# A change to a kernel

A Trainium2 kernel in raw Bass. Each change is traced through the code before it is run; then its result is given, and at the end why.

## The inputs

From the reference program:

~~~python
D_MODEL = 1024
BATCH = 1
SEQ = 512
DEPTH = 1
DEC_BATCH = 1
DEC_SEQ = 64
PAST_LEN = 1024
CHUNK = 64
N_META = 16
POOL_W = D_MODEL // 2
POOL_WINDOWS = (2, 4, 8, 16)
N_POOL_GROUPS = len(POOL_WINDOWS)
POOL_GC = POOL_W // N_POOL_GROUPS
POOL_STATE = max(POOL_WINDOWS) - 1
SB_HEADS = 8
SB_HEAD_DIM = 64
ATTN_W = SB_HEADS * SB_HEAD_DIM
QBLOCK = 128
D_FF = 4 * D_MODEL
IN_W = POOL_W + 3 * ATTN_W + 2 * D_MODEL
LN_EPS = 1e-5
ALPHA = (2.0 * DEPTH) ** 0.25
BETA_INIT = (8.0 * DEPTH) ** -0.25
SB_SCALE = SB_HEAD_DIM ** -0.5
kernel_name = "hybrid_pool_stickbreak_streaming_step"
_drawn_inputs = setup_inputs
def setup_inputs(seed: int = 0) -> dict:
    key = jax.random.key(seed)
    ks = jax.random.split(key, 24)
    def nrm(k, shape, scale):
        return jax.random.normal(k, shape, jnp.float32) * scale
    return {
        "x_prompt": nrm(ks[0], (BATCH, SEQ, D_MODEL), 1.0),
        "x_sample": nrm(ks[1], (DEC_BATCH, DEC_SEQ, D_MODEL), 1.0),
        "cache_k": nrm(ks[2], (DEPTH, DEC_BATCH, PAST_LEN, SB_HEADS, SB_HEAD_DIM), 1.0),
        "cache_v": nrm(ks[3], (DEPTH, DEC_BATCH, PAST_LEN, SB_HEADS, SB_HEAD_DIM), 1.0),
        "state_pool": nrm(ks[4], (DEPTH, DEC_BATCH, POOL_STATE, POOL_W), 1.0),
        "meta": nrm(ks[5], (N_META, D_MODEL), 1.0),
        "ln_in_g": 1.0 + nrm(ks[6], (D_MODEL,), 0.05),
        "ln_in_b": nrm(ks[7], (D_MODEL,), 0.02),
        "w_in": nrm(ks[8], (DEPTH, D_MODEL, IN_W), D_MODEL ** -0.5),
        "b_in": nrm(ks[9], (DEPTH, IN_W), 0.02),
        "w_pool_grp": nrm(ks[10], (DEPTH, N_POOL_GROUPS, POOL_GC, POOL_GC), POOL_GC ** -0.5),
        "pool_scale": 1.0 + nrm(ks[11], (DEPTH, POOL_W), 0.1),
        "w_br_pool": nrm(ks[12], (DEPTH, POOL_W, D_MODEL), POOL_W ** -0.5 * BETA_INIT),
        "w_br_attn": nrm(ks[13], (DEPTH, ATTN_W, D_MODEL), ATTN_W ** -0.5 * BETA_INIT),
        "w_out": nrm(ks[14], (DEPTH, D_MODEL, D_MODEL), D_MODEL ** -0.5 * BETA_INIT),
        "b_out": nrm(ks[15], (DEPTH, D_MODEL), 0.02),
        "ln1_g": 1.0 + nrm(ks[16], (DEPTH, D_MODEL), 0.05),
        "ln1_b": nrm(ks[17], (DEPTH, D_MODEL), 0.02),
        "w_mlp1": nrm(ks[18], (DEPTH, D_MODEL, D_FF), D_MODEL ** -0.5 * BETA_INIT),
        "b_mlp1": nrm(ks[19], (DEPTH, D_FF), 0.02),
        "w_mlp2": nrm(ks[20], (DEPTH, D_FF, D_MODEL), D_FF ** -0.5 * BETA_INIT),
        "b_mlp2": nrm(ks[21], (DEPTH, D_MODEL), 0.02),
        "ln2_g": 1.0 + nrm(ks[22], (DEPTH, D_MODEL), 0.05),
        "ln2_b": nrm(ks[23], (DEPTH, D_MODEL), 0.02),
    }
def setup_inputs(seed=0):
    import zlib
    import numpy as np
    out = dict(_drawn_inputs(seed))
    spreads = {}
    factors = {'cache_k': 8.0,
     'cache_v': 3.957,
     'state_pool': 4.142,
     'ln_in_b': 2.737,
     'pool_scale': 3.919,
     'b_out': 3.435,
     'ln1_b': 2.84,
     'b_mlp1': 6.828,
     'b_mlp2': 3.356,
     'ln2_b': 2.912}
    for name, (base, spread) in spreads.items():
        noise = np.random.default_rng([zlib.crc32(name.encode()), seed]).standard_normal(out[name].shape)
        drawn = base * np.exp(spread * noise) if base else spread * noise
        out[name] = __import__('jax').numpy.asarray(drawn.astype(out[name].dtype))
    for name, factor in factors.items():
        out[name] = (out[name] * factor).astype(out[name].dtype)
    return out
~~~

## The kernel

This version passes the check below. Parts that the changes do not touch are left out, as marked.

~~~python
from contextlib import ExitStack
import concourse.bass as bass
from concourse import mybir
F32 = mybir.dt.float32
F32R = mybir.dt.float32r
BF16 = mybir.dt.bfloat16
ALU = mybir.AluOpType
ACT = mybir.ActivationFunctionType
P = 128
D_MODEL, META, SEQ, DEC, PAST = 1024, 16, 512, 64, 1024
HEADS, HD = 8, 64
ATTN_W, POOL_W, D_FF = HEADS * HD, 512, 4096
POOL_WINDOWS = (2, 4, 8, 16)
STATE = max(POOL_WINDOWS) - 1
T = META + SEQ + DEC
TA = SEQ + DEC
HT, HA = T // 2, TA // 2
KC = D_MODEL // P
PAIRS = HEADS // 2
ALPHA = 2.0 ** 0.25
SB_SCALE = HD ** -0.5
LN_EPS = 1e-5
NEG = -1.0e30
BANK = 512
EXP_AND_LN, SIGMOIDS = 6, 2
UNIT = KC * P
U_K, U_Q, U_V, U_U, U_GATE, U_BR, U_OUT = 0, 4, 8, 12, 16, 32, 40
U_MLP1, U_MLP2 = (48, 80), (64, 96)
UNITS = 112
RAW, SPLIT = 4, 2
N_K, N_Q, N_U, N_GATE, N_BR, N_OUT = 0, 4, 8, 12, 28, 36
N_MLP1, N_MLP2 = (44, 68), (60, 84)
FH = D_FF // P // 2
V_BIN, V_PSCALE, V_BOUT = 0, 32, 36
V_LNIN_G, V_LNIN_B, V_LN1_G, V_LN1_B, V_LN2_G, V_LN2_B = 44, 52, 60, 68, 76, 84
V_B1, V_B2, V_COUNT = 92, 124, 132
C_U, C_Q, C_K, C_GATE = 0, 4, 8, 16
# ... lines 38 to 59 left out
LAG = 4
SHIFT_AFTER = ((), (), (0,), (1, 2), (3, 4), (5,))
# ... lines 62 to 64 left out
    at = 0
# ... lines 66 to 69 left out
def encoder_step(nc, x, wstream, vecs_d, bv_d, kc_d, vc_d, state_d, wpool_d, y_out, k_out, v_out, s_out):
    with ExitStack() as ctx:
        base = 16512
        def sb(name, shape, dt, at):
            return nc.alloc_sbuf_tensor_at(name, [P] + shape, dt, offset=base + 4 * at)
        def sem(name):
            return ctx.enter_context(nc.semaphore(name))
        raw = sb("raw", [RAW, UNIT], F32, 0)
        whi = sb("whi", [SPLIT, UNIT], F32R, 4096)
        wlo = sb("wlo", [SPLIT, UNIT], F32R, 6144)
        h_hi = sb("h_hi", [KC, T], F32R, 8192)
        h_lo = sb("h_lo", [KC, T], F32R, 12928)
# ... lines 82 to 92 left out
        b1_now = sb("b1_now", [4], F32, 19224)
        wpool = sb("wpool", [4, P], F32, 19232)
        A0 = 19744
# ... lines 96 to 109 left out
        inv_d = sb("inv_d", [P], F32, A0 + 32832)
        pool_hi = sb("pool_hi", [4, TA], F32R, A0 + 9216)
        pool_lo = sb("pool_lo", [4, TA], F32R, A0 + 11520)
        mix_hi = sb("mix_hi", [KC, TA], F32R, A0 + 13824)
        mix_lo = sb("mix_lo", [KC, TA], F32R, A0 + 23360)
        br_a = sb("br_a", [2, HA], F32, A0 + 29000)
# ... lines 116 to 123 stand in the diff
        small = ctx.enter_context(nc.psum_tensor("small", [P, BANK], F32))
        zf = z[:, :, :].rearrange("p b n -> p (b n)")
        vecs_in, bv_in, wpool_in = sem("vecs_in"), sem("bv_in"), sem("wpool_in")
        kc_in, vc_in, state_in = sem("kc_in"), sem("vc_in"), sem("state_in")
        x_in = [[sem(f"x_in{h}_{k}") for k in range(KC // 2)] for h in range(2)]
        unit_in = [sem(f"unit_in{s}") for s in range(RAW)]
        hi_split, lo_split = sem("hi_split"), sem("lo_split")
        half_done, unit_done = sem("half_done"), sem("unit_done")
        bank_free = [sem("bank_free0"), sem("bank_free1")]
# ... lines 133 to 138 left out
        sphi_done, splo_done, run_done, tri_done, w_done, pv_done = (
            sem("sphi_done"), sem("splo_done"), sem("run_done"), sem("tri_done"), sem("w_done"), sem("pv_done"))
        attn_hi_done, attn_lo_done = sem("attn_hi_done"), sem("attn_lo_done")
        win_done, ust_done, pooled = sem("win_done"), sem("ust_done"), sem("pooled")
        pool_mm, pool_scaled, pool_hi_done, pool_lo_done = (
            sem("pool_mm"), sem("pool_scaled"), sem("pool_hi_done"), sem("pool_lo_done"))
# ... lines 145 to 151 stand in the diff
            def __init__(self, name, width, r_at, tmp_at, g, b, col, direct, by_dve, sq_slots=2):
                self.w, self.hw, self.g, self.b, self.col = width, width // 2, g, b, col
                self.direct, self.by_dve = direct, by_dve
                self.r = sb(name + "_r", [KC, width], F32, A0 + r_at)
                t = [sb(f"{name}_{s}", [n, width], F32, A0 + tmp_at + o * width)
# ... lines 157 to 165 left out
                self.s = {s: sem(f"{name}_{s}") for s in names}
                self.half_d = [sem(f"{name}_half_d{h}") for h in range(2)] if name == "ln_in" else None
                last = KC - direct
                self.terms = last if direct else KC // 2
                self.per = {"half_sq": last, "terms": self.terms, "msq": 1, "mean": 1, "var": 2, "guess": 3, "rstd": 2,
                            "scaled": KC, "hi": KC, "lo": KC, "centred_v": by_dve[0], "centred_g": KC - by_dve[0]}
# ... lines 172 to 179 stand in the diff
            def cols(self, h):
                return slice(h * self.hw, (h + 1) * self.hw)
            def shift_bank(self, h):
                return z[:, 2, 0:self.hw] if h == 0 else small[:, 0:self.hw]
            def mean_bank(self, h):
                return z[:, h, 0:self.hw]
            def sq_bank(self, h):
# ... lines 187 to 197 stand in the diff
        def _(sp):
            def load_unit(q4, j, first=False):
                if not first:
                    sp.wait_ge(lo_split, (q4 - 1) * RAW + j + 1)
                sp.dma_start(raw[:, j, :], wstream[q4 * RAW + j]).then_inc(unit_in[j], 16)
# ... lines 203 to 228 left out
        def _(pe):
            def split_ready(q4, j):
                pe.wait_ge(lo_split, 4 * q4 + j + 1)
            def product(out, j, k, hi, lo, first, last):
                w_h, w_l = whi[:, j % SPLIT, bass.ts(k, P)], wlo[:, j % SPLIT, bass.ts(k, P)]
# ... lines 234 to 236 left out
            def linear(q4, j, n, hi, lo, col, hw, chunk0=0, chunk_ready=None, part=(True, True)):
                split_ready(q4, j)
                opens, closes = part
                def free(h):
# ... lines 241 to 280 left out
            def norm_shift(ln, h):
                pe.matmul(ln.shift_bank(h), inv_d[:, :], ln.r[:, 0, ln.cols(h)], start=True, stop=True)\
                    .then_inc(ln.s["shift_mm"], 1)
# ... lines 284 to 483 left out
            pe.wait_ge(attn_lo_done, 2 + HEADS - 1)
            branch_attn(0, 0)
            branch_attn(0, 1)
            for m in range(1, 8):
# ... lines 488 to 508 stand in the diff
                def mlp2(it, units=4):
                    for j in range(units):
                        pe.wait_ge(f_lo_done, 2 * FH * s + FH * (j % 2 + 1))
                        linear(U_MLP2[s] // 4 + it, j, N_MLP2[s] + 2 * it + j // 2, f_hi, f_lo, 0, HA,
                               chunk0=KC * (j % 2), part=(j % 2 == 0, j % 2 == 1))
# ... lines 514 to 543 left out
        def _(act):
            def apart():
                act.wait_ge(consts, 1)
            def split(q4, j):
                act.wait_ge(unit_in[j], 16 * (q4 + 1))
# ... lines 549 to 554 stand in the diff
                act.add_instruction(mybir.InstLoadActFuncSet(
                    name=nc.get_next_instruction_name(), act_func_set_id=table_set, engine=act.engine))
            def square_chunk(ln, k, par):
                act.wait_ge(ln.s["d"], k + 1)
                if not isinstance(k, int):
                    act.wait_ge(ln.s["sumsq"], k - 1)
                elif k >= 2:
                    act.wait_ge(ln.s["sumsq"], max(k - 2, 1))
                nc.scalar.activation(ln.sq[:, par, :], ln.r[:, bass.ds(k, 1), :], ACT.Square)\
                    .then_inc(ln.s["sq"], 1)
            def square_half(ln, k, h):
                i = k - ln.direct
                act.wait_ge(*ln.d_ready(h, i))
                slot = k if ln is ln_in else k % 2
                if ln is not ln_in:
                    act.wait_ge(ln.s["sumsq"], k - 2)
                nc.scalar.activation(ln.sq[:, slot, ln.cols(h)], ln.r[:, k, ln.cols(h)], ACT.Square)\
                    .then_inc(ln.s["half_sq"], 1)
            def mean_out(ln, h):
                act.wait_ge(*ln.count("terms", h, ln.terms))
                nc.scalar.activation(ln.var[:, 0, ln.cols(h)], ln.mean_bank(h), ACT.Square)\
                    .then_inc(ln.s["msq"], 1)
                nc.scalar.activation(ln.mean[:, 0, ln.cols(h)], ln.mean_bank(h), ACT.Copy)\
                    .then_inc(ln.s["mean"], 1)
            def root(ln, h):
                c = ln.cols(h)
                rstd = ln.rstd[:, 0, c]
                act.wait_ge(*ln.count("var", h, 2))
                nc.scalar.activation(rstd, ln.var[:, 0, c], ACT.Ln).then_inc(ln.s["guess"], 1)
                act.wait_ge(*ln.count("guess", h, 1))
                nc.scalar.activation(rstd, rstd, ACT.Exp, scale=-0.5).then_inc(ln.s["guess"], 1)
                act.wait_ge(*ln.count("guess", h, 2))
                nc.scalar.activation(ln.sumsq[:, 0, c], rstd, ACT.Square).then_inc(ln.s["guess"], 1)
            def norm_hi(ln, k, h):
                act.wait_ge(*ln.count("scaled", h, k + 1))
                c = ln.cols(h)
                out = ln.r[:, k, c] if ln is ln2 else h_hi[:, k, ln.col + c.start:ln.col + c.stop]
                nc.scalar.activation(out, ln.r[:, k, c], ACT.Identity, bias=vec(ln.b + k))\
                    .then_inc(ln.s["hi"], 1)
# ... lines 594 to 695 left out
            def after_half(u, h):
                if h:
                    split((u + 2) // 4, (u + 2) % 4)
                elif u < U_GATE:
                    m = u - U_U
                    act.wait_ge(half_done, N_U + m + 1)
                    nc.scalar.activation(u_t[:, m, 0:HT], lin[:, 0, 0:HT], ACT.Identity,
                                         bias=vec(V_BIN + C_U + m)).then_inc(bank_free[0], 1)
                else:
                    m = u - U_GATE
                    act.wait_ge(half_done, N_GATE + m + 1)
                    nc.scalar.activation(gates[:, m // KC, m % KC, 0:HA], lin[:, 0, 0:HA], ACT.Identity,
                                         bias=vec(V_BIN + C_GATE + m)).then_inc(bank_free[0], 1)
# ... lines 709 to 724 left out
                    after_half(u, h)
                head_out_hi(i)
            act.wait_ge(v_stored, 32)
            use_tables(SIGMOIDS)
# ... lines 729 to 734 stand in the diff
                    split_next(U_BR // 4 + m // 4, m % 4)
                for h in range(2):
                    act.wait_ge(br_summed, 2 * m + h + 1)
                    nc.scalar.activation(mix_hi[:, m, h * HA:(h + 1) * HA], br_a[:, h, :], ACT.Copy)\
# ... lines 739 to 803 stand in the diff
                        if h == 0:
                            act.wait_ge(f_lo_done, 2 * (FH * s + c))
                            act.wait_ge(half_done, N_MLP1[s] + c + 1)
                        else:
                            act.wait_ge(unit_done, U_MLP1[s] + c + 1)
                        nc.scalar.activation(relu_t[:, h, :], lin[:, h, 0:HA], ACT.Relu,
                                             bias=b1_now[:, j:j + 1]).then_inc(bank_free[h], 1)
                        act.wait_ge(bank_free[h], N_MLP1[s] + c + 1)
                        apart()
# ... lines 813 to 820 stand in the diff
                    with act.Fori(0, 4) as it:
                        for j in range(4):
                            m = 2 * it + j // 2
                            split_next(U_MLP2[0] // 4 + it, j)
                            if j % 2:
                                act.wait_ge(half_done, N_MLP2[0] + m + 1)
# ... lines 827 to 862 left out
        def _(dve):
            tt = nc.vector.tensor_tensor
            stt = nc.vector.scalar_tensor_tensor
            def split(q4, j):
                dve.wait_ge(hi_split, 4 * q4 + j + 1)
                tt(wlo[:, j % SPLIT, :], raw[:, j, :], whi[:, j % SPLIT, :].bitcast(F32), ALU.subtract)\
# ... lines 869 to 874 stand in the diff
                                        ALU.mult).then_inc(ln.s["shift"], 1)
            def shifted(ln, k):
                tt(ln.r[:, bass.ds(k, 1), :], ln.r[:, bass.ds(k, 1), :], ln.shift[:, 0:1, :], ALU.subtract)\
                    .then_inc(ln.s["d"], 1)
# ... lines 879 to 881 left out
            def variance(ln, h):
                c = ln.cols(h)
                dve.wait_ge(*ln.count("msq", h, 1))
                nc.vector.scalar_tensor_tensor(out=ln.var[:, 0, c], in0=ln.sq_bank(h), scalar=LN_EPS,
                                               in1=ln.var[:, 0, c], op0=ALU.add, op1=ALU.subtract)\
                    .then_inc(ln.s["var"], 1)
                dve.wait_ge(*ln.count("var", h, 1))
                nc.vector.tensor_scalar(ln.var[:, 0, c], ln.var[:, 0, c], LN_EPS, None, ALU.max)\
                    .then_inc(ln.s["var"], 1)
            def centre(ln, h):
                c = ln.cols(h)
                if ln.by_dve[h]:
                    dve.wait_ge(*ln.count("mean", h, 1))
                for k in range(ln.by_dve[h]):
                    tt(ln.r[:, k, c], ln.r[:, k, c], ln.mean[:, 0, c], ALU.subtract)\
                        .then_inc(ln.s["centred_v"], 1)
            def inverse(ln, h):
                c = ln.cols(h)
                dve.wait_ge(*ln.count("guess", h, 3))
                stt(out=ln.sumsq[:, 0, c], in0=ln.var[:, 0, c], scalar=-0.5, in1=ln.sumsq[:, 0, c],
                    op0=ALU.mult, op1=ALU.mult).then_inc(ln.s["rstd"], 1)
                dve.wait_ge(*ln.count("rstd", h, 1))
                stt(out=ln.rstd[:, 0, c], in0=ln.sumsq[:, 0, c], scalar=1.5, in1=ln.rstd[:, 0, c],
                    op0=ALU.add, op1=ALU.mult).then_inc(ln.s["rstd"], 1)
                dve.wait_ge(*ln.count("rstd", h, 2))
# ... lines 907 to 914 left out
            def norm_lo(ln, k, h):
                c = ln.cols(h)
                cc = slice(ln.col + c.start, ln.col + c.stop)
# ... lines 918 to 920 left out
            def scale_half(ln, h, between=None):
                for k in range(KC):
                    norm_scale(ln, k, h)
                    if ln is not ln2 and k:
                        norm_lo(ln, k - 1, h)
                    if between is not None:
                        between(k)
                if ln is not ln2:
                    norm_lo(ln, KC - 1, h)
# ... lines 930 to 1071 left out
            for i in range(ITEMS):
# ... lines 1073 to 1085 left out
                if i == ITEMS - 1:
                    pool_lo_part(0, slice(0, SEQ), u_t[:, :, META:UP])
                    pool_lo_part(1, slice(SEQ, TA), u_t[:, :, UP + STATE:UT])
                for u, h in AFTER[i]:
                    after_half(u, h)
                head_out_lo(i)
                if ITEMS - 5 <= i <= ITEMS - 3:
# ... lines 1093 to 1098 stand in the diff
                    dve.wait_ge(half_done, N_BR + m + 1) if h == 0 else dve.wait_ge(unit_done, U_BR + m + 1)
                    dve.wait_ge(sig_done, 2 * m + 2)
                    if m:
                        dve.wait_ge(mix_lo_done, 2 * m + h - 1)
                    tt(br_a[:, h, :], lin[:, h, 0:HA], gates[:, 0, m, cols], ALU.mult)
                    tt(br_b[:, h, :], xo[:, h, 0:HA], gates[:, 1, m, cols], ALU.mult).then_inc(bank_free[h], 1)
                    dve.wait_ge(bank_free[h], N_BR + m + 1)
                    tt(br_a[:, h, :], br_a[:, h, :], br_b[:, h, :], ALU.add).then_inc(br_summed, 1)
                    if h == 0 and m:
                        split_next(U_BR // 4 + m // 4, m % 4)
# ... lines 1109 to 1185 stand in the diff
                        dve.wait_ge(bank_free[h], N_MLP1[s] + c + 1)
                        tt(relu_sq[:, h, :], relu_t[:, h, :], relu_t[:, h, :], ALU.mult).then_inc(f_sq_done, 1)
                        dve.wait_ge(f_sq_done, 2 * (FH * s + c) + h + 1)
                        dve.wait_ge(f_hi_done, 2 * (FH * s + c) + h + 1)
                        cols = slice(h * HA, (h + 1) * HA)
# ... lines 1191 to 1198 stand in the diff
                    with dve.Fori(0, 4) as it:
                        for j in range(4):
                            m = 2 * it + j // 2
                            split_next(U_MLP2[0] // 4 + it, j)
# ... lines 1203 to 1212 left out
                else:
                    dve.wait_ge(ln2_added, 2 * KC)
                    U4 = U_MLP2[1] // 4
                    def add_half(it, m, h):
# ... lines 1217 to 1220 left out
                        cols = slice(h * HA, (h + 1) * HA)
# ... lines 1222 to 1231 left out
                    nc.vector.tensor_copy(ln2.var[:, 0, 0:1], ln2.r[:, 0, TA - 1:TA]).then_inc(ln2.s["res"], 1)
# ... lines 1233 to 1269 left out
        def _(pool):
            nc.gpsimd.memset(inv_d[:, :], 1.0 / D_MODEL).then_inc(made, 1)
            def centre(ln, h, first=0, stop=KC):
                pool.wait_ge(*ln.count("mean", h, 1))
                c = ln.cols(h)
                for k in range(max(first, ln.by_dve[h]), stop):
                    nc.gpsimd.tensor_tensor(ln.r[:, k, c], ln.r[:, k, c], ln.mean[:, 0, c], ALU.subtract)\
                        .then_inc(ln.s["centred_g"], 1)
            def lo_part(u):
                pool.wait_ge(hi_split, u + 1)
                nc.gpsimd.tensor_tensor(wlo[:, u % SPLIT, :], raw[:, u % RAW, :],
                                        whi[:, u % SPLIT, :].bitcast(F32), ALU.subtract).then_inc(lo_split, 1)
# ... lines 1282 to 1334 left out
            done = 2
# ... lines 1336 to 1358 left out
            def add_chunk(ln, k, par):
                pool.wait_ge(ln.s["d"], k + 1)
                first = isinstance(k, int) and k == 1
                if not first:
                    pool.wait_ge(ln.s["sum"], k - 1)
                nc.gpsimd.tensor_tensor(ln.sum[:, 0:1, :], ln.r[:, 0:1, :] if first else ln.sum[:, 0:1, :],
                                        ln.r[:, bass.ds(k, 1), :], ALU.add).then_inc(ln.s["sum"], 1)
                pool.wait_ge(ln.s["sq"], k + 1)
                if not first:
# ... lines 1368 to 1381 stand in the diff
            centre(ln2, 1)
def kernel(**inputs):
    import numpy as np
    import concourse.bacc as bacc
# ... lines 1386 to 1399 left out
    cols = [a["b_in"][0], a["pool_scale"][0], a["b_out"][0], a["ln_in_g"], a["ln_in_b"], a["ln1_g"][0],
# ... lines 1401 to 1424 left out
~~~

## The check

Each version is built for the chip and then run in the instruction-level simulator with its race detector on. The run must end, and the outputs must be finite and agree with the reference within bounds. A version can fail by a data race, a semaphore race, a deadlock, NaN or inf, wrong values, a read of memory that it has not written, or a refusal by the build. The simulator fills memory that was never written with NaN and refuses most reads of bytes that still belong to an earlier tile.

## Change 1, to the kernel above

~~~diff
--- before.py
+++ after.py
@@ -116,8 +116,17 @@
         br_b = sb("br_b", [2, HA], F32, A0 + 29576)
         f_hi = sb("f_hi", [FH, TA], F32R, A0 + 4608)
         f_lo = sb("f_lo", [FH, TA], F32R, A0 + 13824)
-        relu_t = sb("relu_t", [2, HA], F32, A0 + 29000)
-        relu_sq = sb("relu_sq", [2, HA], F32, A0 + 29576)
+        relu_t = sb("relu_t", [2, HA], F32, 17664)
+        relu_sq = sb("relu_sq", [2, HA], F32, 18240)
+        stay_hi = [sb(f"stay_hi{i}", [2, UNIT], F32R, A0 + at) for i, at in enumerate((4608, 9216, 18432))]
+        stay_lo = [sb(f"stay_lo{i}", [2, UNIT], F32R, A0 + at + 2 * UNIT) for i, at in enumerate((4608, 9216, 18432))]
+        r1 = sb("r1", [KC, TA], F32, A0)
+        sum1, sumsq1, var1, rstd1, mean1 = (
+            sb(name, [TA], F32, A0 + 27968 + i * TA)
+            for i, name in enumerate(("sum1", "sumsq1", "var1", "rstd1", "mean1")))
+        sq1 = sb("sq1", [2, TA], F32, A0 + 27968 + 5 * TA)
+        first_r = sb("first_r", [TA], F32R, A0 + 27968 + 7 * TA)
+        ones_r = sb("ones_r", [P], F32R, A0 + 32576)
         z = ctx.enter_context(nc.psum_tensor("z", [P, 3, BANK], F32))
         xo = ctx.enter_context(nc.psum_tensor("xo", [P, 2, BANK], F32))
         lin = ctx.enter_context(nc.psum_tensor("lin", [P, 2, BANK], F32))
@@ -145,7 +154,14 @@
         sig_done, br_summed, mix_hi_done, mix_lo_done = (
             sem("sig_done"), sem("br_summed"), sem("mix_hi_done"), sem("mix_lo_done"))
         shift1_done, pair_added, pair_sq_added = sem("shift1_done"), sem("pair_added"), sem("pair_sq_added")
-        hi_added, prepared = sem("hi_added"), sem("prepared")
+        n1_prep1, n1_prep, n1_first, n1_shift, n1_d0 = (
+            sem("n1_prep1"), sem("n1_prep"), sem("n1_first"), sem("n1_shift"), sem("n1_d0"))
+        n1_sq, n1_sum, n1_sumsq, n1_terms = sem("n1_sq"), sem("n1_sum"), sem("n1_sumsq"), sem("n1_terms")
+        n1_msq, n1_mean, n1_var, n1_guess, n1_rstd = (
+            sem("n1_msq"), sem("n1_mean"), sem("n1_var"), sem("n1_guess"), sem("n1_rstd"))
+        n1_centred_v, n1_centred_g, n1_scaled, n1_hi, n1_lo = (
+            sem("n1_centred_v"), sem("n1_centred_g"), sem("n1_scaled"), sem("n1_hi"), sem("n1_lo"))
+        ones_made = sem("ones_made")
         b1_loaded, ln2_added = sem("b1_loaded"), sem("ln2_added")
         f_hi_done, f_sq_done, f_lo_done = sem("f_hi_done"), sem("f_sq_done"), sem("f_lo_done")
         class Norm:
@@ -172,8 +188,6 @@
             def count(self, name, h, n):
                 return self.s[name], h * self.per[name] + n
             def d_ready(self, h, i):
-                if self is ln1:
-                    return bank_free[i], N_OUT + 6 + h + 1
                 if self is ln2:
                     return bank_free[h], N_MLP2[1] + 8
                 return self.half_d[h], i + 1
@@ -187,11 +201,31 @@
                 return xo[:, h, 0:self.hw]
         ln_in = Norm("ln_in", T, 18752, 23488, V_LNIN_G, V_LNIN_B, 0, 0, (3, 0), KC)
         pair_sum = (ln_in.sum, ln_in.sumsq, sb("pair_sum2", [1, T], F32, A0 + 23488 + 14 * T))
-        ln1 = Norm("ln1", TA, 0, 4608, V_LN1_G, V_LN1_B, META, 6, (0, 0))
         ln2 = Norm("ln2", TA, 0, 23040, V_LN2_G, V_LN2_B, META, 7, (0, 0))
         block = ctx.enter_context(nc.Block())
         def vec(col):
             return vecs[:, bass.ds(col, 1)]
+        BY_DVE1 = 4
+        def half(h):
+            return slice(h * HA, (h + 1) * HA)
+        def out_home(m):
+            if m < 2:
+                return whi[:, m, :], wlo[:, m, :]
+            return stay_hi[m // 2 - 1][:, m % 2, :], stay_lo[m // 2 - 1][:, m % 2, :]
+        def mlp1_home(j):
+            if j < 2:
+                return whi[:, j, :], wlo[:, j, :]
+            return stay_hi[1][:, j - 2, :], stay_lo[1][:, j - 2, :]
+        def r1_ready(m, h):
+            if m == 0:
+                return n1_d0, h + 1
+            return bank_free[m % 2], N_OUT + 4 * h + m // 2 + 1
+        def r1_mean(h):
+            return z[:, h, 0:HA]
+        def r1_sq(h):
+            return xo[:, h, 0:HA]
+        def r1_shift(h):
+            return z[:, 2, 0:HA] if h == 0 else small[:, 0:HA]
         def v_bank(t):
             return xo[:, t, :] if t < 2 else lin[:, t - 2, :] if t < 4 else small[:, :]
         @block.sync
@@ -488,21 +522,73 @@
                 for h in range(2):
                     branch_pool(m, h)
                     branch_attn(m, h)
-            for m in range(6):
-                linear(U_OUT // 4 + m // 4, m % 4, N_OUT + m, mix_hi, mix_lo, 0, HA,
-                       chunk_ready=(lambda k, h: pe.wait_ge(mix_lo_done, 2 * k + h + 1)) if m == 0 else None)
-                if m == 1:
-                    pe.wait_ge(ln1.s["res"], 1)
-                    norm_shift(ln1, 0)
-                    norm_shift(ln1, 1)
-            linear_pair(U_OUT + 6, N_OUT + 6, mix_hi, mix_lo, 0, HA, between=lambda: norm_sums(ln1, 0))
-            norm_sums(ln1, 1)
+            def kept(out, home, k, hi, lo, first, last):
+                w_h, w_l = home[0][:, bass.ts(k, P)], home[1][:, bass.ts(k, P)]
+                pe.matmul(out, w_h, hi, start=first, stop=False)
+                pe.matmul(out, w_h, lo, start=False, stop=False)
+                return pe.matmul(out, w_l, hi, start=False, stop=last)
+            def r1_sums(h):
+                pe.wait_ge(n1_sum, 7 * (h + 1))
+                pe.matmul(r1_mean(h), inv_d[:, :], sum1[:, half(h)], start=True, stop=True)
+                pe.wait_ge(n1_sumsq, 7 * (h + 1))
+                pe.matmul(r1_sq(h), inv_d[:, :], sumsq1[:, half(h)], start=True, stop=True).then_inc(n1_terms, 1)
+            def out_pass(h):
+                c = half(h)
+                for m in range(KC):
+                    bank = lin[:, m % 2, 0:HA]
+                    if h == 0:
+                        pe.wait_ge(lo_split, U_OUT + m + 1)
+                    pe.wait_ge(bank_free[m % 2], N_OUT + 4 * h + m // 2)
+                    for k in range(KC):
+                        if m == 0:
+                            pe.wait_ge(mix_lo_done, 2 * k + h + 1)
+                        last = kept(bank, out_home(m), k, mix_hi[:, k, c], mix_lo[:, k, c], k == 0,
+                                    m == 0 and k == KC - 1)
+                    if m:
+                        if m == 1:
+                            pe.wait_ge(ones_made, 1)
+                            pe.wait_ge(n1_first, h + 1)
+                        last = pe.matmul(bank, ones_r[:, :], first_r[:, c], start=False, stop=True)
+                    last.then_inc(unit_done if h else half_done, 1)
+                    if m == 1:
+                        pe.matmul(r1_shift(h), ones_r[:, :], first_r[:, c], start=True, stop=True)\
+                            .then_inc(n1_shift, 1)
+                    if h == 1 and m == 0:
+                        r1_sums(0)
+            out_pass(0)
+            out_pass(1)
+            def mlp1_kept(j, h, k):
+                c = slice(META + h * HA, META + (h + 1) * HA)
+                return kept(lin[:, j % 2, 0:HA], mlp1_home(j), k, h_hi[:, k, c], h_lo[:, k, c], k == 0, k == KC - 1)
+            for j in range(4):
+                pe.wait_ge(lo_split, U_MLP1[0] + j + 1)
+                pe.wait_ge(bank_free[j % 2], N_MLP1[0] + j // 2)
+                for k in range(KC):
+                    if j == 0:
+                        pe.wait_ge(n1_lo, k + 1)
+                    last = mlp1_kept(j, 0, k)
+                last.then_inc(half_done, 1)
+                if j == 0:
+                    r1_sums(1)
+            for k in range(KC + LAG):
+                if k < KC:
+                    if k == 0:
+                        pe.wait_ge(bank_free[0], N_MLP1[0] + 2)
+                    pe.wait_ge(n1_lo, KC + k + 1)
+                    last = mlp1_kept(0, 1, k)
+                    if k == KC - 1:
+                        last.then_inc(unit_done, 1)
+                if k >= LAG:
+                    if k == LAG:
+                        pe.wait_ge(bank_free[1], N_MLP1[0] + 2)
+                    last = mlp1_kept(1, 1, k - LAG)
+            last.then_inc(unit_done, 1)
+            for j in range(2, 4):
+                pe.wait_ge(bank_free[j % 2], N_MLP1[0] + 3)
+                for k in range(KC):
+                    last = mlp1_kept(j, 1, k)
+                last.then_inc(unit_done, 1)
             for s in range(2):
-                if s == 0:
-                    linear_pair(U_MLP1[0], N_MLP1[0], h_hi, h_lo, META, HA,
-                                chunk_ready=lambda k, h: pe.wait_ge(*ln1.count("lo", h, k + 1)))
-                    for j in range(2, 4):
-                        linear(U_MLP1[0] // 4, j, N_MLP1[0] + j, h_hi, h_lo, META, HA)
                 with pe.Fori(1 - s, FH // 4) as it:
                     for j in range(4):
                         linear(U_MLP1[s] // 4 + it, j, N_MLP1[s] + 4 * it + j, h_hi, h_lo, META, HA)
@@ -549,6 +635,10 @@
                 if not (isinstance(q4, int) and 4 * q4 + j < SPLIT):
                     act.wait_ge(unit_done, 4 * q4 + j - 1)
                 nc.scalar.activation(whi[:, j % SPLIT, :], raw[:, j, :], ACT.Copy).then_inc(hi_split, 1)
+            def split_kept(u, home, free):
+                act.wait_ge(unit_in[u % RAW], 16 * (u // RAW + 1))
+                act.wait_ge(unit_done, free)
+                nc.scalar.activation(home[0], raw[:, u % RAW, :], ACT.Copy).then_inc(hi_split, 1)
             def split_next(q4, j):
                 split(q4 + (j + 1) // 4, (j + 1) % 4)
             def use_tables(table_set):
@@ -729,6 +819,11 @@
             def gate(m):
                 for g in range(2):
                     nc.scalar.activation(gates[:, g, m, :], gates[:, g, m, :], ACT.Sigmoid).then_inc(sig_done, 1)
+            def residual_hi(m):
+                act.wait_ge(bank_free[0], N_BR + m + 1)
+                act.wait_ge(bank_free[1], N_BR + m + 1)
+                nc.scalar.activation(r1[:, m, :], h_hi[:, m, META:T].bitcast(F32), ACT.Identity,
+                                     bias=vec(V_BOUT + m), scale=ALPHA).then_inc(n1_prep1, 1)
             gate(0)
             for m in range(8):
                 if m:
@@ -739,65 +834,109 @@
                         .then_inc(mix_hi_done, 1)
                     if h == 0 and m < 7:
                         gate(m + 1)
+                if m:
+                    residual_hi(m - 1)
             use_tables(EXP_AND_LN)
-            def out_half(m, h, bank):
-                nc.scalar.activation(ln1.r[:, m, ln1.cols(h)], lin[:, bank, 0:HA], ACT.Identity,
-                                     bias=vec(V_BOUT + m)).then_inc(bank_free[bank], 1)
-            for m in range(6):
-                split_next(U_OUT // 4 + m // 4, m % 4)
-                act.wait_ge(half_done, N_OUT + m + 1)
-                out_half(m, 0, 0)
-                for k in SHIFT_AFTER[m - 1] if m else ():
-                    square_chunk(ln1, k, k % 2)
-                act.wait_ge(unit_done, U_OUT + m + 1)
-                out_half(m, 1, 1)
-            split(U_OUT // 4 + 1, 3)
-            square_chunk(ln1, 5, 1)
-            square_half(ln1, 6, 0)
-            square_half(ln1, 7, 0)
-            mean_out(ln1, 0)
-            root(ln1, 0)
-            split(U_MLP1[0] // 4, 0)
-            square_half(ln1, 6, 1)
-            for k in range(KC):
-                norm_hi(ln1, k, 0)
-                if k == 1:
-                    square_half(ln1, 7, 1)
-                    split(U_MLP1[0] // 4, 1)
-                if k == 4:
-                    mean_out(ln1, 1)
-                if k == 5:
-                    root(ln1, 1)
+            def split_out(m):
+                if m >= 2:
+                    act.wait_ge(bank_free[0], N_OUT)
+                    act.wait_ge(bank_free[1], N_OUT)
+                split_kept(U_OUT + m, out_home(m), U_OUT - 1 + min(m, 1))
+            def first_chunk(h):
+                act.wait_ge(bank_free[0], N_OUT + 4 * h + 1)
+                nc.scalar.activation(first_r[:, half(h)], r1[:, 0, half(h)], ACT.Copy, scale=-1.0)\
+                    .then_inc(n1_first, 1)
+            def square1(m, h):
+                act.wait_ge(*r1_ready(m, h))
+                if m >= 2:
+                    act.wait_ge(n1_sumsq, 7 * h + max(m - 2, 1))
+                nc.scalar.activation(sq1[:, m % 2, half(h)], r1[:, m, half(h)], ACT.Square).then_inc(n1_sq, 1)
+            def mean1_out(h):
+                act.wait_ge(n1_terms, h + 1)
+                nc.scalar.activation(var1[:, half(h)], r1_mean(h), ACT.Square).then_inc(n1_msq, 1)
+                nc.scalar.activation(mean1[:, half(h)], r1_mean(h), ACT.Copy).then_inc(n1_mean, 1)
+            def root1(h):
+                c = half(h)
+                act.wait_ge(n1_var, 2 * h + 2)
+                nc.scalar.activation(rstd1[:, c], var1[:, c], ACT.Ln).then_inc(n1_guess, 1)
+                act.wait_ge(n1_guess, 3 * h + 1)
+                nc.scalar.activation(rstd1[:, c], rstd1[:, c], ACT.Exp, scale=-0.5).then_inc(n1_guess, 1)
+                act.wait_ge(n1_guess, 3 * h + 2)
+                nc.scalar.activation(sumsq1[:, c], rstd1[:, c], ACT.Square).then_inc(n1_guess, 1)
+            def norm1_hi(k, h):
+                act.wait_ge(n1_scaled, KC * h + k + 1)
+                nc.scalar.activation(h_hi[:, k, META + h * HA:META + (h + 1) * HA], r1[:, k, half(h)], ACT.Identity,
+                                     bias=vec(V_LN1_B + k)).then_inc(n1_hi, 1)
+            def split_mlp1(j):
+                split_kept(U_MLP1[0] + j, mlp1_home(j), U_OUT + (1, 2, 5, 6)[j])
+            residual_hi(7)
+            split_out(1)
+            split_out(2)
+            first_chunk(0)
+            for m in range(1, 8):
+                if m + 2 < KC:
+                    split_out(m + 2)
+                square1(m - 1, 0)
+            square1(7, 0)
+            split_mlp1(0)
+            first_chunk(1)
+            mean1_out(0)
+            root1(0)
+            split_mlp1(1)
+            norm1_hi(0, 0)
+            square1(0, 1)
+            norm1_hi(1, 0)
+            norm1_hi(2, 0)
+            square1(1, 1)
+            norm1_hi(3, 0)
+            norm1_hi(4, 0)
+            square1(2, 1)
+            norm1_hi(5, 0)
+            norm1_hi(6, 0)
+            square1(3, 1)
+            norm1_hi(7, 0)
+            split_mlp1(2)
+            square1(4, 1)
+            split_mlp1(3)
+            square1(5, 1)
+            square1(6, 1)
+            square1(7, 1)
             def load_b1(col):
                 nc.scalar.activation(b1_now[:, :], vecs[:, bass.ds(col, 4)], ACT.Copy).then_inc(b1_loaded, 1)
-            def hidden_tile(e, h):
+            def hidden_tile(j, h):
+                i, e = 4 * h + j, j % 2
                 if h:
-                    act.wait_ge(f_lo_done, e + 1)
-                    act.wait_ge(unit_done, U_MLP1[0] + e + 1)
+                    act.wait_ge(unit_done, U_MLP1[0] + j + 1)
                 else:
-                    act.wait_ge(half_done, N_MLP1[0] + e + 1)
+                    act.wait_ge(half_done, N_MLP1[0] + j + 1)
+                if i >= 2:
+                    act.wait_ge(f_lo_done, i - 1)
                 nc.scalar.activation(relu_t[:, e, :], lin[:, e, 0:HA], ACT.Relu,
-                                     bias=b1_now[:, e:e + 1]).then_inc(bank_free[e], 1)
-                act.wait_ge(bank_free[e], N_MLP1[0] + h + 1)
-                nc.scalar.activation(f_hi[:, e, h * HA:(h + 1) * HA], relu_t[:, e, :],
-                                     ACT.Square).then_inc(f_hi_done, 1)
+                                     bias=b1_now[:, j:j + 1]).then_inc(bank_free[e], 1)
+                act.wait_ge(bank_free[e], N_MLP1[0] + i // 2 + 1)
+                nc.scalar.activation(f_hi[:, j, half(h)], relu_t[:, e, :], ACT.Square).then_inc(f_hi_done, 1)
             load_b1(V_B1)
             act.wait_ge(b1_loaded, 1)
-            for k in range(KC):
-                norm_hi(ln1, k, 1)
-                if k == 1:
-                    hidden_tile(0, 0)
-                if k == 4:
-                    hidden_tile(1, 0)
-            split(U_MLP1[0] // 4, 2)
+            hidden_tile(0, 0)
+            mean1_out(1)
+            root1(1)
+            hidden_tile(1, 0)
+            for k in range(3):
+                norm1_hi(k, 1)
+            hidden_tile(2, 0)
+            for k in range(3, 6):
+                norm1_hi(k, 1)
+            hidden_tile(3, 0)
+            for k in range(6, 8):
+                norm1_hi(k, 1)
             hidden_tile(0, 1)
-            hidden_tile(1, 1)
+            split(U_MLP1[0] // 4 + 1, 0)
+            for j in range(1, 4):
+                hidden_tile(j, 1)
             def hidden(s, it):
-                first = isinstance(it, int)
-                if not first:
-                    load_b1(V_B1 + FH * s + 4 * it)
-                    act.wait_ge(b1_loaded, FH // 4 * s + it + 1)
-                for j in range(2 if first else 0, 4):
+                load_b1(V_B1 + FH * s + 4 * it)
+                act.wait_ge(b1_loaded, FH // 4 * s + it + 1)
+                for j in range(4):
                     c = 4 * it + j
                     split_next(U_MLP1[s] // 4 + it, j)
                     for h in range(2):
@@ -813,8 +952,6 @@
                         nc.scalar.activation(f_hi[:, bass.ds(c, 1), h * HA:(h + 1) * HA], relu_t[:, h:h + 1, :],
                                              ACT.Square).then_inc(f_hi_done, 1)
             for s in range(2):
-                if s == 0:
-                    hidden(0, 0)
                 with act.Fori(1 - s, FH // 4) as it:
                     hidden(s, it)
                 if s == 0:
@@ -869,6 +1006,9 @@
                     .then_inc(lo_split, 1)
             def split_next(q4, j):
                 split(q4 + (j + 1) // 4, (j + 1) % 4)
+            def split_kept(u, home):
+                dve.wait_ge(hi_split, u + 1)
+                tt(home[1], raw[:, u % RAW, :], home[0].bitcast(F32), ALU.subtract).then_inc(lo_split, 1)
             def norm_shift(ln, h):
                 dve.wait_ge(ln.s["shift_mm"], h + 1)
                 nc.vector.tensor_scalar(ln.shift[:, 0, ln.cols(h)], ln.shift_bank(h), D_MODEL / P, None,
@@ -1093,6 +1233,10 @@
                     pool_scale(i - (ITEMS - 5))
                 if i == ITEMS - 2:
                     pool_scale(4)
+            def residual_lo(m):
+                dve.wait_ge(n1_prep1, m + 1)
+                stt(out=r1[:, m, :], in0=h_lo[:, m, META:T].bitcast(F32), scalar=ALPHA, in1=r1[:, m, :],
+                    op0=ALU.mult, op1=ALU.add).then_inc(n1_prep, 1)
             for m in range(8):
                 for h in range(2):
                     cols = slice(h * HA, (h + 1) * HA)
@@ -1109,77 +1253,120 @@
                     dve.wait_ge(mix_hi_done, 2 * m + h + 1)
                     tt(mix_lo[:, m, cols], br_a[:, h, :], mix_hi[:, m, cols].bitcast(F32), ALU.subtract)\
                         .then_inc(mix_lo_done, 1)
-            def add_residual(m):
-                for part, done in ((h_hi, hi_added), (h_lo, ln1.s["res"])):
-                    stt(out=ln1.r[:, m, :], in0=part[:, m, META:T].bitcast(F32), scalar=ALPHA,
-                        in1=ln1.r[:, m, :], op0=ALU.mult, op1=ALU.add).then_inc(done, 1)
-                    dve.wait_ge(done, m + 1)
-            def prepare(m):
-                n = 2 * (m - 6)
-                h_cols = slice(META, T)
-                nc.vector.tensor_scalar(ln1.r[:, m, :], h_hi[:, m, h_cols].bitcast(F32), ALPHA, None, ALU.mult)\
-                    .then_inc(prepared, 1)
-                dve.wait_ge(prepared, n + 1)
-                stt(out=ln1.r[:, m, :], in0=h_lo[:, m, h_cols].bitcast(F32), scalar=ALPHA, in1=ln1.r[:, m, :],
-                    op0=ALU.mult, op1=ALU.add).then_inc(prepared, 1)
-            for m in range(6):
-                split_next(U_OUT // 4 + m // 4, m % 4)
-                dve.wait_ge(bank_free[0], N_OUT + m + 1)
-                dve.wait_ge(bank_free[1], N_OUT + m + 1)
-                if m == 5:
-                    split(U_OUT // 4 + 1, 3)
-                add_residual(m)
-                if m == 2:
-                    norm_shift(ln1, 0)
-                    norm_shift(ln1, 1)
-                    dve.wait_ge(ln1.s["shift"], 2)
-                for k in SHIFT_AFTER[m]:
-                    shifted(ln1, k)
-                if m < 2:
-                    prepare(6 + m)
-                if m in (3, 4):
-                    dve.wait_ge(prepared, 4)
-                    tt(ln1.r[:, m + 3, :], ln1.r[:, m + 3, :], ln1.shift[:, 0, :], ALU.subtract)\
-                        .then_inc(prepared, 1)
+                if m:
+                    residual_lo(m - 1)
             def out_half(m, h):
                 if h == 0:
                     dve.wait_ge(half_done, N_OUT + m + 1)
+                    dve.wait_ge(n1_prep, m + 1)
                 else:
                     dve.wait_ge(unit_done, U_OUT + m + 1)
-                c = ln1.cols(h)
-                stt(out=ln1.r[:, m, c], in0=lin[:, m - 6, 0:HA], scalar=vec(V_BOUT + m), in1=ln1.r[:, m, c],
-                    op0=ALU.add, op1=ALU.add).then_inc(bank_free[m - 6], 1)
-            dve.wait_ge(prepared, 6)
-            out_half(6, 0)
-            out_half(7, 0)
-            variance(ln1, 0)
-            inverse(ln1, 0)
-            out_half(6, 1)
-            def between_1(k):
-                if k == 1:
-                    out_half(7, 1)
-                if k == 5:
-                    variance(ln1, 1)
-                if k == 6:
-                    inverse(ln1, 1)
-            scale_half(ln1, 0, between_1)
-            scale_half(ln1, 1)
-            def hidden_tile(e, h):
-                i = 2 * h + e
-                dve.wait_ge(bank_free[e], N_MLP1[0] + h + 1)
+                tt(r1[:, m, half(h)], lin[:, m % 2, 0:HA], r1[:, m, half(h)], ALU.add).then_inc(bank_free[m % 2], 1)
+            def first_shifted(h):
+                dve.wait_ge(n1_shift, h + 1)
+                tt(r1[:, 0, half(h)], r1_shift(h), r1[:, 0, half(h)], ALU.add).then_inc(n1_d0, 1)
+            def variance1(h):
+                c = half(h)
+                dve.wait_ge(n1_msq, h + 1)
+                stt(out=var1[:, c], in0=r1_sq(h), scalar=LN_EPS, in1=var1[:, c], op0=ALU.add, op1=ALU.subtract)\
+                    .then_inc(n1_var, 1)
+                dve.wait_ge(n1_var, 2 * h + 1)
+                nc.vector.tensor_scalar(var1[:, c], var1[:, c], LN_EPS, None, ALU.max).then_inc(n1_var, 1)
+            def centre1(h):
+                dve.wait_ge(n1_mean, h + 1)
+                for k in range(BY_DVE1):
+                    tt(r1[:, k, half(h)], r1[:, k, half(h)], r1_mean(h), ALU.subtract).then_inc(n1_centred_v, 1)
+            def inverse1(h):
+                c = half(h)
+                dve.wait_ge(n1_guess, 3 * h + 3)
+                stt(out=sumsq1[:, c], in0=var1[:, c], scalar=-0.5, in1=sumsq1[:, c], op0=ALU.mult, op1=ALU.mult)\
+                    .then_inc(n1_rstd, 1)
+                dve.wait_ge(n1_rstd, 2 * h + 1)
+                stt(out=r1_shift(h), in0=sumsq1[:, c], scalar=1.5, in1=rstd1[:, c], op0=ALU.add, op1=ALU.mult)\
+                    .then_inc(n1_rstd, 1)
+                dve.wait_ge(n1_rstd, 2 * h + 2)
+            def scale1(k, h):
+                if k < BY_DVE1:
+                    dve.wait_ge(n1_centred_v, BY_DVE1 * h + k + 1)
+                else:
+                    dve.wait_ge(n1_centred_g, (KC - BY_DVE1) * h + k - BY_DVE1 + 1)
+                stt(out=r1[:, k, half(h)], in0=r1[:, k, half(h)], scalar=vec(V_LN1_G + k), in1=r1_shift(h),
+                    op0=ALU.mult, op1=ALU.mult).then_inc(n1_scaled, 1)
+            def norm1_lo(k, h):
+                cc = slice(META + h * HA, META + (h + 1) * HA)
+                dve.wait_ge(n1_hi, KC * h + k + 1)
+                stt(out=h_lo[:, k, cc], in0=r1[:, k, half(h)], scalar=vec(V_LN1_B + k),
+                    in1=h_hi[:, k, cc].bitcast(F32), op0=ALU.add, op1=ALU.subtract).then_inc(n1_lo, 1)
+            def hidden_tile(j, h):
+                i, e = 4 * h + j, j % 2
+                dve.wait_ge(bank_free[e], N_MLP1[0] + i // 2 + 1)
                 tt(relu_sq[:, e, :], relu_t[:, e, :], relu_t[:, e, :], ALU.mult).then_inc(f_sq_done, 1)
                 dve.wait_ge(f_sq_done, i + 1)
                 dve.wait_ge(f_hi_done, i + 1)
-                tt(f_lo[:, e, h * HA:(h + 1) * HA], relu_sq[:, e, :],
-                   f_hi[:, e, h * HA:(h + 1) * HA].bitcast(F32), ALU.subtract).then_inc(f_lo_done, 1)
+                tt(f_lo[:, j, half(h)], relu_sq[:, e, :], f_hi[:, j, half(h)].bitcast(F32), ALU.subtract)\
+                    .then_inc(f_lo_done, 1)
+            def split_out(m):
+                split_kept(U_OUT + m, out_home(m))
+            def split_mlp1(j):
+                split_kept(U_MLP1[0] + j, mlp1_home(j))
+            residual_lo(7)
+            split_out(1)
+            split_out(2)
+            for m in range(KC):
+                out_half(m, 0)
+                if m == 1:
+                    first_shifted(0)
+                if m + 3 < KC:
+                    split_out(m + 3)
+            out_half(0, 1)
+            split_mlp1(0)
+            variance1(0)
+            centre1(0)
+            out_half(1, 1)
+            first_shifted(1)
+            inverse1(0)
+            scale1(0, 0)
+            scale1(1, 0)
+            norm1_lo(0, 0)
+            split_mlp1(1)
+            out_half(2, 1)
+            for k in (2, 3, 4):
+                scale1(k, 0)
+                norm1_lo(k - 1, 0)
+            out_half(3, 1)
+            for k in (5, 6, 7):
+                scale1(k, 0)
+                norm1_lo(k - 1, 0)
+            out_half(4, 1)
+            norm1_lo(7, 0)
+            split_mlp1(2)
+            out_half(5, 1)
+            split_mlp1(3)
+            out_half(6, 1)
+            out_half(7, 1)
             hidden_tile(0, 0)
+            variance1(1)
+            centre1(1)
+            inverse1(1)
+            scale1(0, 1)
             hidden_tile(1, 0)
-            split(U_MLP1[0] // 4, 2)
+            for k in (1, 2, 3):
+                scale1(k, 1)
+                norm1_lo(k - 1, 1)
+            hidden_tile(2, 0)
+            for k in (4, 5, 6):
+                scale1(k, 1)
+                norm1_lo(k - 1, 1)
+            hidden_tile(3, 0)
+            scale1(7, 1)
+            norm1_lo(6, 1)
+            norm1_lo(7, 1)
             hidden_tile(0, 1)
-            hidden_tile(1, 1)
+            split(U_MLP1[0] // 4 + 1, 0)
+            for j in range(1, 4):
+                hidden_tile(j, 1)
             def hidden(s, it):
-                first = isinstance(it, int)
-                for j in range(2 if first else 0, 4):
+                for j in range(4):
                     c = 4 * it + j
                     split_next(U_MLP1[s] // 4 + it, j)
                     for h in range(2):
@@ -1191,8 +1378,6 @@
                         tt(f_lo[:, bass.ds(c, 1), cols], relu_sq[:, h:h + 1, :],
                            f_hi[:, bass.ds(c, 1), cols].bitcast(F32), ALU.subtract).then_inc(f_lo_done, 1)
             for s in range(2):
-                if s == 0:
-                    hidden(0, 0)
                 with dve.Fori(1 - s, FH // 4) as it:
                     hidden(s, it)
                 if s == 0:
@@ -1368,14 +1553,33 @@
                     pool.wait_ge(ln.s["sumsq"], k - 1)
                 nc.gpsimd.tensor_tensor(ln.sumsq[:, 0, :], ln.sq[:, 0, :] if first else ln.sumsq[:, 0, :],
                                         ln.sq[:, par, :], ALU.add).then_inc(ln.s["sumsq"], 1)
-            for k in range(1, ln1.direct):
-                add_chunk(ln1, k, k % 2)
-            centre(ln1, 0, 0, 3)
-            lo_part(U_MLP1[0])
-            centre(ln1, 0, 3, 6)
-            lo_part(U_MLP1[0] + 1)
-            centre(ln1, 0, 6)
-            centre(ln1, 1)
+            pool.wait_ge(pooled, 1)
+            nc.gpsimd.memset(ones_r[:, :].bitcast(F32), 1.0 / P).then_inc(ones_made, 1)
+            def add1(m, h):
+                c = half(h)
+                pool.wait_ge(*r1_ready(m, h))
+                if m == 1:
+                    pool.wait_ge(*r1_ready(0, h))
+                else:
+                    pool.wait_ge(n1_sum, 7 * h + m - 1)
+                nc.gpsimd.tensor_tensor(sum1[:, c], r1[:, 0, c] if m == 1 else sum1[:, c], r1[:, m, c], ALU.add)\
+                    .then_inc(n1_sum, 1)
+                pool.wait_ge(n1_sq, KC * h + m + 1)
+                if m > 1:
+                    pool.wait_ge(n1_sumsq, 7 * h + m - 1)
+                nc.gpsimd.tensor_tensor(sumsq1[:, c], sq1[:, 0, c] if m == 1 else sumsq1[:, c], sq1[:, m % 2, c],
+                                        ALU.add).then_inc(n1_sumsq, 1)
+            def centre1(h):
+                pool.wait_ge(n1_mean, h + 1)
+                for k in range(BY_DVE1, KC):
+                    nc.gpsimd.tensor_tensor(r1[:, k, half(h)], r1[:, k, half(h)], mean1[:, half(h)], ALU.subtract)\
+                        .then_inc(n1_centred_g, 1)
+            for m in range(1, KC):
+                add1(m, 0)
+            centre1(0)
+            for m in range(1, KC):
+                add1(m, 1)
+            centre1(1)
             for k in range(1, ln2.direct):
                 add_chunk(ln2, k, k % 2)
             centre(ln2, 0)
~~~

### Trace

1. The hunks in order.
 - Allocation: `relu_t`/`relu_sq` move to words 17664 and 18240. New: `stay_hi/lo`, `r1`, `sum1`…`mean1`, `sq1`, `first_r`, `ones_r`.
 - Semaphores: `hi_added`, `prepared` and `ln1`'s set go; `n1_*` and `ones_made` arrive.
 - Helpers: `out_home`, `mlp1_home`, `r1_ready`, and banks `z`, `xo`, `small`.
 - PE: the out projection runs as two half passes over kept weights; the first four MLP1 units are also kept.
 - ACT, DVE and Pool: new norm 1, splits and hidden tiles; the peeled `hidden(0, 0)` goes.

2. Space, in words above A0. `r1` takes 0..4608. The stays take 4608..8704, 9216..13312 and 18432..22528. `mix_hi` is 13824..18432 and `mix_lo` 23360..27968. The statistics start at 27968, `first_r` is 32000..32576, `ones_r` 32576..32704, and `inv_d` starts at 32832. The top is (19744+32960)·4+16512 = 227328 bytes, and 224 KiB is 229376. It fits, and no two live new buffers overlap.

3. Does `relu_t` at 17664 hit live data? `h_lo` is 12928+8·592 = 17664, so it ends exactly there. The two buffers reach 18816, below `b1_now` at 19224. The tenants are in left-out lines 82 to 92. A tenant dead after attention would be harmless; this stays open.

4. Does `r1` overwrite live gates? The placement of `gates` is left out. Its indexing gives [2, 8, 576]. If it sits at A0, `gates[0,m]` coincides with `r1[m]`. `residual_hi(m)` waits `bank_free[0/1] >= N_BR+m+1`, raised by the DVE product that follows the read of `gates[:, 0, m]`. The same waits at m=7 give 36 = `N_OUT`, and `split_out(m>=2)` waits for 36 on both banks before touching the stays over the pool and branch operands. The waits fit that layout.

5. Out pass counts. Each bank gets 4 increments per half. At h=0, m=0 PE waits for 36 and m=2 waits for 37, given by `out_half(0,0)`. At h=1, m=0 it waits for 40, and m=6 for 43. The end is 44 = `N_MLP1[0]`. `half_done` goes 36 to 44 and `unit_done` 40 to 48. Every constant matches.

6. Accumulation. `kept` stops only for m=0. For m≥1 the `ones_r` by `first_r` product closes the group with -mean(chunk 0). Chunk 0 gets the same number from `r1_shift`, through `first_shifted`. All chunks are shifted alike, so the norm is unchanged. `first_chunk(h)` reads `r1[0]` after `bank_free[0] >= 37+4h`; `first_shifted` overwrites it only after `n1_shift`, which follows `n1_first`. That chain also covers the DVE read-after-write.

7. Is there a cycle in the first half? DVE: `out_half(0,0)`, `split_out(3)`, `out_half(1,0)`, `first_shifted(0)`, `split_out(4)`. ACT: `first_chunk(0)`, `split_out(3)`, `square1(0,0)`, `split_out(4)`, `square1(1,0)`, `split_out(5)`. `square1(0,0)` needs `n1_d0`, which DVE gives before it waits for split 4. `square1(2,0)` needs `out_half(2,0)`, which precedes DVE's `split_out(5)`. Split 7 comes after `square1(3,0)` and DVE has done `out_half(3,0)` by then. No cycle.

8. `sq1` slots. `square1(2)` waits `n1_sumsq >= 1`, which frees slots 0 and 1; m=4 waits for 2; at h=1, m=2 waits for 8. Pool's `n1_sq >= 8h+m+1` agrees with the ACT order. `add1(1)` waits for both chunks 0 and 1.

9. Second half. PE finishes m=0 (`unit_done` 41), then `r1_sums(0)` needs `n1_sum` 7 and `n1_sumsq` 7; Pool needs `square1(7,0)`, issued before ACT's `split_mlp1(0)`. PE m=1 needs `n1_first` 2, which ACT issues next. ACT's `split_mlp1(1)` waits for 42. DVE's `variance1(0)` needs `n1_msq`, and `inverse1(0)` needs three guesses, which need `n1_var` 2. All are already issued. `square1(2,1)` needs `n1_sumsq` 8, and Pool's `add1(1,1)` needs `n1_sq` 10, given by `square1(1,1)`. `square1(3,1)` needs `out_half(3,1)`, issued before `scale1(5,0)`. This closes.

10. Weight reuse. MLP1 units 48 and 49 take `whi` slots 0 and 1 after `unit_done` 41 and 42. Units 50 and 51 take `stay_hi[1]` slots 0 and 1, held by out units 4 and 5, after 45 and 46. `lo_split` stays in unit order, for these units all on DVE, so the loader's raw-slot waits remain true.

11. PSUM. DVE writes `r1_shift(h)` in fp32 in `z` bank 2 or `small`, after PE's shift was consumed. ACT's reads of `r1_mean` end before `n1_mean`, so DVE's `centre1` read of that bank does not meet them. `r1_sums(1)` uses `z` bank 1 and `xo` bank 1 while half 0 sits in other banks. No DVE instruction has two PSUM inputs. The Trainium skill's collision rule is kept.

12. Norm handoff. `n1_scaled`, `n1_hi` and `n1_lo` each count half 0's eight chunks, then half 1's. Chunks 0..3 wait `n1_centred_v` 4h+k+1; chunk 4 waits `n1_centred_g` 4h+1. `norm1_lo` always trails the matching scale, and ACT's order meets it.

13. Hidden tiles. Tile i=4h+j uses bank j%2 and waits 44+i//2+1. PE waits 44, 44, 45, 45, then 46 and 46, then 47 and 47. `relu_t[e]` is reused after `f_lo_done >= i-1`, so tile i-2 is finished. Could `split(13,0)` block? It waits `unit_done` 51, which needs `bank_free[0]` 47, given by `hidden_tile(0,1)` just before it. PE's j=3 needs tile 5, issued after the split, and the split does not need j=3. In the lagged loop, unit 0's increment is taken at k=7 and unit 1's at the end.

14. Interleave of half 1: ACT's `mean1_out(1)` needs `n1_terms` 2, issued by PE after j=0. DVE's `hidden_tile(1,0)` follows `inverse1(1)` and `scale1(0,1)`, and ACT's follows `root1(1)`. No engine waits on a later one.

15. Entry to the loop: it=1, c=4. `f_lo_done` is 8 = 2c, both banks are at 48, `half_done` goes to 49, and `b1_loaded` waits for 2. All agree. `f_hi` chunks 8 to 15 cover `stay[1]`, written only after `unit_done` 52. Chunks 0 to 3 cover `stay[0]`, finished in the out pass.

16. Legality. `first_r` is written as F32R. `ones_r` is written through a bitcast to F32 with exactly 1/128; whether the builder wants a rounded producer for F32R is unseen. Its memset precedes `ones_made`, which PE waits on. Semaphores: 20 added, 2 removed, plus `ln1`'s set, whose `s[...]` names in use number about 19. The total hardly moves.

17. Weighing. No count, bank or slot fails. What remains is unseen: the tenants of words 17664 to 18816, the earlier users of the statistics area, and the `ones_r` bitcast. The riskiest new access is `residual_hi` writing `r1[m]` during the branch loop, closed by its two waits on `bank_free` at `N_BR + m + 1`. The forecast is that the version passes.

Verdict before the run: it passes the check (chance of passing: 80 in 100).

### Result

The version passed the check. It also gave the right result on a Trainium2 chip.

## Why change 1 passed

A near version failed with a data race:

~~~text
PsumBankConflict: PSUM bank conflict (core 0): DVE READ(z) and the earlier Activation READ(z) both use PSUM bank 0, partitions 0-31, and nothing orders them: the earlier instruction is Activation instruction #315 and engine DVE is only synchronized with Activation instructions through #314.
Prior Instruction I-5424 : ACT Activation out=[dt.float32@mean1_103_set:[[576, 128], [1, 288]]] in=[dt.float32@z_set:[[1536, 128], [1, 288]], 0, 1, 0] func=ActivationFunctionType.Copy  update:S[n1_mean]++1
[cut]
~~~

From that version to this one:

~~~diff
--- before.py
+++ after.py
@@ -1274,4 +1274,5 @@
                 nc.vector.tensor_scalar(var1[:, c], var1[:, c], LN_EPS, None, ALU.max).then_inc(n1_var, 1)
             def centre1(h):
+                dve.wait_ge(n1_mean, h + 1)
                 for k in range(BY_DVE1):
                     tt(r1[:, k, half(h)], r1[:, k, half(h)], r1_mean(h), ALU.subtract).then_inc(n1_centred_v, 1)
~~~

The place most open to a break is `z` bank h. ACT reads it twice in `mean1_out(h)`: a Square into `var1`, counted by `n1_msq`, then a Copy into `mean1`, counted by `n1_mean`. DVE's `centre1(h)` reads the same bank through `r1_mean(h)` for chunks 0 to 3.

`variance1(h)` waits only on `n1_msq` and `n1_var`, and its PSUM input is `r1_sq(h)` in `xo`. It therefore orders DVE behind the Square, not behind the Copy. `dve.wait_ge(n1_mean, h + 1)` adds the missing edge.

Without that line, the message names `ACT Activation` with `func=ActivationFunctionType.Copy`, output `mean1` and update `S[n1_mean]++1`, against a DVE read of `z` bank 0. DVE was synchronised only through instruction #314, likely the Square, while the Copy is #315. Bank 0 is `r1_mean(0)`.

The deciding rule is from the Trainium skill's PSUM page: two engines may not access one bank and quadrant at once, and read against read counts. The message applies the same rule. By that page the near version is also a hazard on a chip, though no chip run of it is shown.

The old `centre` carries the same wait under `if ln.by_dve[h]:`; `ln1` had `(0, 0)`, so DVE centred nothing there.

The trace in hindsight. The forecast was right. Step 11 decided it: it says ACT's reads of `r1_mean` end before `n1_mean`, so `centre1` does not meet them. That holds only with the DVE wait on `n1_mean`, which the near version lacks and which the step does not quote.

Step 15 is false where it says "Chunks 0 to 3 cover `stay[0]`". That pair takes 4608 to 8704, which is 4096 words at 576 per chunk, so it lies under chunks 0 to 7. Its last readers are out units 2 and 3, finished in the second half pass.

Step 3 rested on left-out tenants of 17664 to 18816, and step 4 assumed that `gates` sits at A0. The pass settles that neither area clashes in this kernel and that the build takes the `ones_r` bitcast of step 16.

To carry over. When work that reads a PSUM bank is moved to a second engine, check that it waits for the last read of that bank and quadrant by the first engine, not only for an earlier one, because two reads collide as well.
